# A change to a kernel

A Trainium2 kernel in raw Bass. Each change is traced through the code before it is run; then its result is given, and at the end why.

## The inputs

From the reference program:

~~~python
D_MODEL = 1024
BATCH = 1
SEQ = 1024
DEPTH = 1
GRID_W = 64
CTX_LEN = 256
EPS = 1e-6
ROPE_THETA = 10000.0
Q_BLOCK = 128
BRANCH_WIDTH = D_MODEL // 2
N_BRANCH = 3
DA_HEADS = 4
DA_V_DIM = BRANCH_WIDTH // DA_HEADS
DA_QK_DIM = DA_V_DIM // 2
POOL_WINDOWS = (2, 4, 8, 16)
POOL_GROUPS = 4
POOL_GROUP = BRANCH_WIDTH // POOL_GROUPS
WA_HEAD_DIM = 64
WA_HEADS = BRANCH_WIDTH // WA_HEAD_DIM
WA_KV_HEADS = 2
WA_GROUP = WA_HEADS // WA_KV_HEADS
WA_WINDOW = 128
WA_BLOCK = 128
D_FF = ((8 * D_MODEL + 3 * 256 - 1) // (3 * 256)) * 256
IN_SPLITS = (
    DA_HEADS * 2 * DA_QK_DIM,
    DA_HEADS * 2 * DA_QK_DIM,
    DA_HEADS * DA_V_DIM,
    BRANCH_WIDTH,
    WA_HEADS * WA_HEAD_DIM,
    WA_KV_HEADS * WA_HEAD_DIM,
    WA_KV_HEADS * WA_HEAD_DIM,
    N_BRANCH * D_MODEL,
)
kernel_name = 'hybrid_diffattn_pool_swa_adaln_block'
_drawn_inputs = setup_inputs
def setup_inputs(seed: int = 0) -> dict:
    key = jax.random.key(seed)
    ks = jax.random.split(key, 17)
    def nrm(k, shape, s):
        return jax.random.normal(k, shape, jnp.float32) * s
    return {
        'x': nrm(ks[0], (BATCH, SEQ, D_MODEL), 1.0),
        'c': nrm(ks[1], (BATCH, D_MODEL), 1.0),
        'ctx': nrm(ks[2], (BATCH, CTX_LEN, D_MODEL), 1.0),
        'c_ctx': nrm(ks[3], (D_MODEL,), 1.0),
        'w_ada': nrm(ks[4], (DEPTH, D_MODEL, 6 * D_MODEL), 0.5 * D_MODEL ** -0.5),
        'b_ada': nrm(ks[5], (DEPTH, 6 * D_MODEL), 0.02),
        'norm_g': 1.0 + nrm(ks[6], (DEPTH, 4, D_MODEL), 0.02),
        'w_in': nrm(ks[7], (DEPTH, D_MODEL, IN_WIDTH), D_MODEL ** -0.5),
        'da_lambda': nrm(ks[8], (DEPTH, 4, DA_QK_DIM), 0.1),
        'da_subln_g': 1.0 + nrm(ks[9], (DEPTH, DA_V_DIM), 0.02),
        'pool_w': nrm(ks[10], (DEPTH, POOL_GROUPS, POOL_GROUP, POOL_GROUP), POOL_GROUP ** -0.5),
        'pool_scale': 1.0 + nrm(ks[11], (DEPTH, BRANCH_WIDTH), 0.02),
        'wa_sink': nrm(ks[12], (DEPTH, WA_HEADS), 0.5),
        'w_branch': nrm(ks[13], (DEPTH, N_BRANCH, BRANCH_WIDTH, D_MODEL), BRANCH_WIDTH ** -0.5),
        'w_out': nrm(ks[14], (DEPTH, D_MODEL, D_MODEL), D_MODEL ** -0.5),
        'w_ffn_in': nrm(ks[15], (DEPTH, D_MODEL, 2 * D_FF), D_MODEL ** -0.5),
        'w_ffn_out': nrm(ks[16], (DEPTH, D_FF, D_MODEL), D_FF ** -0.5),
    }
def setup_inputs(seed=0):
    import zlib
    import numpy as np
    out = dict(_drawn_inputs(seed))
    spreads = {}
    factors = {'norm_g': 4.145, 'da_lambda': 5.024, 'da_subln_g': 8.0, 'pool_scale': 8.0, 'wa_sink': 8.0}
    for name, (base, spread) in spreads.items():
        noise = np.random.default_rng([zlib.crc32(name.encode()), seed]).standard_normal(out[name].shape)
        drawn = base * np.exp(spread * noise) if base else spread * noise
        out[name] = jnp.asarray(drawn.astype(out[name].dtype))
    for name, factor in factors.items():
        out[name] = (out[name] * factor).astype(out[name].dtype)
    return out
~~~

## The kernel

This version passes the check below. Parts that the changes do not touch are left out, as marked.

~~~python
import math
from contextlib import ExitStack
import numpy as np
import concourse.bass as bass
from concourse import mybir
F32 = mybir.dt.float32
F32R = mybir.dt.float32r
BF16 = mybir.dt.bfloat16
ALU = mybir.AluOpType
ACT = mybir.ActivationFunctionType
AX = mybir.AxisListType
P = 128
D = 1024
SEQ = 1024
CTX = 256
TOK = SEQ + CTX
KC = D // P
TL = SEQ // P
TT = TOK // P
HALF = 512
NH = SEQ // HALF
GRID_W = 64
# ... lines 23 to 40 left out
def parts_product(pe, out, stat, mov, first, last):
    (sh, sl), (mh, ml) = stat, mov
    pe.matmul(out, sh, mh, start=first, stop=False)
    pe.matmul(out, sh, ml, start=False, stop=False)
    return pe.matmul(out, sl, mh, start=False, stop=last)
class Chain:
    def __init__(self, eng, sem, base=0):
        self.eng, self.sem, self.base, self.n = eng, sem, base, 0
    def did(self, ins):
        ins.then_inc(self.sem, 1)
        self.n += 1
    def settle(self):
        self.eng.wait_ge(self.sem, self.base + self.n)
    def link(self, ins):
        self.did(ins)
        self.settle()
def prepare(nc, sem, banks, io, keep):
    h_hi, h_lo, ident, neg_lam, sub_g = keep["h_hi"], keep["h_lo"], keep["ident"], keep["neg_lam"], keep["sub_g"]
    AW = 256
    ADA, BUFS = 2 * D // AW, 4
    UN = [(c, k) for c in range(3) for k in range(KC)]
    with ExitStack() as ctx:
        sb = lambda n, s, d=F32: ctx.enter_context(nc.sbuf_tensor(n, s, d))
        xt = sb("xt", [P, TT, D])
        ada = [sb(f"ada{j}", [P, KC, AW]) for j in range(BUFS)]
        junk = sb("junk", [P, D])
        full = sb("full", [P, 4, HALF])
        row = sb("ada_row", [2, 2 * D])
        ROW_BANKS = 2 * D // HALF
        rows = keep["psum"][0:2, 4 * HALF:8 * HALF]
        cond = sb("cond", [P, 2, KC])
        econd = sb("econd", [P, 2, KC])
        silu = sb("silu", [P, KC, 2])
        ada_b = sb("ada_b", [P, 48])
        norm_g = sb("norm_g", [P, 4, KC])
        mod = sb("mod", [P, 2 * KC, 2])
        A = sb("A", [P, KC, 2])
        lamv = sb("lamv", [P, 4, HD])
        lamp = sb("lamp", [P, 2, HD])
        lamd = sb("lamd", [P, 4])
        ss = sb("ss", [P, TT])
        rs = sb("rs", [P, TT])
# ... lines 83 to 89 stand in the diff
        lam_dots, lam_exp = sem("pr_lam_dots"), sem("pr_lam_exp")
        CH = [range(0, 4), range(4, 8), range(8, 10)]
        block = ctx.enter_context(nc.Block())
        @block.sync
        def _(sp):
            for dst, src in ((cond, io["cT"]), (ada_b, io["b_adaT"]), (norm_g, io["norm_gT"]), (ident, io["ident"]),
                             (sub_g, io["sub_g"])):
                sp.dma_start(dst[:], src).then_inc(small_in, 16)
            sp.dma_start(lamv[:].rearrange("p a b -> p (a b)"),
                         io["da_lambda"].to_broadcast([P, 4 * HD])).then_inc(small_in, 16)
# ... lines 100 to 110 stand in the diff
            for j in range(2):
                sp.dma_start(keep["w_raw"][j][:], io["w_tok"][j]).then_inc(keep["w_in"][j], 16)
        @block.tensor
        def _(pe):
            pe.wait_ge(silu_ready, 1)
            for j in range(ADA):
                pe.wait_ge(ada_in[j % BUFS], 16 * (j // BUFS + 1))
                for k in range(KC):
# ... lines 119 to 135 stand in the diff
            act.activation(econd[:], cond[:], ACT.Exp, scale=-1.0).then_inc(e_ready, 1)
# ... lines 137 to 142 stand in the diff
                    act.wait_ge(sq_done, t)
                act.activation(junk[:], xt[:, t, :], ACT.Square, accum_out=ss[:, t:t + 1]).then_inc(sq_done, 1)
                if t == CH[t // 4][-1]:
                    act.wait_ge(mean_ready, t // 4 + 1)
                    act.activation(rs[:, t // 4 * 4:t + 1], ss[:, t // 4 * 4:t + 1], ACT.Sqrt).then_inc(rs_ready, 1)
            act.wait_ge(ab_ready, 2)
            for u, (c, k) in enumerate(UN):
                w = len(CH[c]) * P
                act.wait_ge(turned, u + 1)
                if u >= 4:
                    act.wait_ge(lo_ready[u % 2], u // 2 - 1)
                i = 1 if c == 2 else 0
                act.activation(full[:, u % 4, 0:w], banks[u % 4][:, 0:w], ACT.Identity, scale=A[:, k, i:i + 1],
                               bias=mod[:, k, i:i + 1]).then_inc(full_ready, 1)
        def low_part(eng, u, c, k):
            w, t0 = len(CH[c]) * P, CH[c][0] * P
            eng.wait_ge(hi_ready, u + 1)
            eng.tensor_tensor(h_lo[:, k, t0:t0 + w], full[:, u % 4, 0:w], h_hi[:, k, t0:t0 + w].bitcast(F32),
                              ALU.subtract).then_inc(lo_ready[u % 2], 1)
        @block.gpsimd
        def _(pool):
            for u, (c, k) in enumerate(UN):
                if u % 2:
                    low_part(pool, u, c, k)
        @block.vector
        def _(v):
            ch = Chain(v, dve)
            v.wait_ge(small_in, 96)
            v.wait_ge(e_ready, 1)
            ch.link(v.tensor_scalar(econd[:], econd[:], 1.0, None, ALU.add))
            ch.link(v.reciprocal(econd[:], econd[:]))
            v.tensor_tensor(silu[:].rearrange("p k c -> p c k"), cond[:], econd[:], ALU.mult).then_inc(silu_ready, 1)
            ch.link(v.tensor_tensor(keep["silu_x"][:], cond[:, 0, :], econd[:, 0, :], ALU.mult))
            for i in range(2):
                ins = v.tensor_tensor_reduce(out=lamp[:, i, :], in0=lamv[:, 2 * i, :], in1=lamv[:, 2 * i + 1, :],
                                             scale=1.0, scalar=0.0, op0=ALU.mult, op1=ALU.add,
                                             accum_out=lamd[:, i:i + 1])
            ins.then_inc(lam_dots, 1)
            v.wait_ge(lam_exp, 1)
# ... lines 182 to 199 stand in the diff
            ch.settle()
            for i in range(2):
# ... lines 202 to 207 stand in the diff
                if u % 2 == 0:
                    low_part(v, u, c, k)
def project(nc, sem, banks, io, keep):
    h_hi, h_lo, ident = keep["h_hi"], keep["h_lo"], keep["ident"]
    with ExitStack() as ctx:
        sb = lambda n, s, d=F32: ctx.enter_context(nc.sbuf_tensor(n, s, d))
        w_raw, w_in = keep["w_raw"], keep["w_in"]
        w_hi = [sb(f"w_hi{j}", [P, KC, GW], F32R) for j in range(2)]
        w_lo = [sb(f"w_lo{j}", [P, KC, GW], F32R) for j in range(2)]
        cosT, sinT = sb("cosT", [P, TL, HD]), sb("sinT", [P, TL, HD])
        raw = [sb(f"raw{j}", [P, GW]) for j in range(2)]
        rot = sb("rot", [P, UNITS, HD])
        swp = sb("swp", [P, UNITS, HD])
        cut = [sb(f"cut{j}", [P, UNITS, 2, HD], F32R) for j in range(2)]
        st = keep["st"]
        table_in = sem("pj_table_in")
# ... lines 224 to 232 left out
        def tiles(kind):
            return TL if kind == "q" else TT
        LOOP_KINDS, LAST_KINDS = ("kv", "kv"), ("kv", "q")
        LAST = 2
        def item(it, j, t):
            return (it * 2 + j) * TT + t
        def uses(it, j, t):
            return (it * 2 + j) * (TT // 2) + t // 2
# ... lines 241 to 269 left out
        def _(pe):
# ... lines 271 to 280 left out
            def turn_units(it, j, t, kind):
# ... lines 282 to 284 left out
                for u in range(units):
                    mm = pe.transpose(banks[4 + 2 * (t % 2) + u // 4][:, (u % 4) * P:(u % 4 + 1) * P],
                                      cut[t % 2][:, u, :, :].rearrange("p a d -> p (a d)").bitcast(F32), ident[:])
# ... lines 288 to 301 left out
        def _(act):
            def weight_hi(group, slot, k, landed):
                act.wait_ge(w_in[slot], landed)
                act.activation(w_hi[slot][:, k, :], w_raw[slot][:, k, :], ACT.Copy).then_inc(w_hi_ready, 1)
            def copy_units(it, j, t, kind):
# ... lines 307 to 311 left out
                ins = act.activation(st[t % 2][:, 0:n, :], banks[b][:, 0:n * P].rearrange("p (u n) -> p u n", n=P), ACT.Copy)
                if units > 4:
                    ins = act.activation(st[t % 2][:, 4:units, :],
                                         banks[b + 1][:, 0:(units - 4) * P].rearrange("p (u n) -> p u n", n=P), ACT.Copy)
                ins.then_inc(st_ready, 1)
            def turn(it, kinds, more):
                todo = [(j, t, kind) for j, kind in enumerate(kinds) for t in range(tiles(kind))]
                for i, (j, t, kind) in enumerate(todo):
# ... lines 320 to 323 left out
                    act.activation(raw[t % 2][:, col:GW], banks[(2 * j + t) % 4][:, col:GW], ACT.Copy).then_inc(raw_ready, 1)
                    if (j == 0 or more) and t < KC:
                        weight_hi(it * 2 + j + 1, 1 - j, t, 16 * (it + j + 1))
                    if j == 1 and not more and t < 2:
                        act.wait_ge(keep["f_in"][t], 16)
                        act.activation(keep["f_hi"][t][:], keep["f_raw"][t][:], ACT.Copy).then_inc(f_hi_ready, 1)
# ... lines 330 to 343 left out
        def weight_lo(eng, group, slot):
            for k in range(KC):
                eng.wait_ge(w_hi_ready, group * KC + k + 1)
                eng.tensor_tensor(w_lo[slot][:, k, :], w_raw[slot][:, k, :], w_hi[slot][:, k, :].bitcast(F32),
# ... lines 348 to 359 left out
        def _(v):
            def cut_tile(ch, it, j, t, kind):
                col, units, has_v = content(kind, t)
                src, c = raw[t % 2], cut[t % 2]
                v.wait_ge(raw_ready, item(it, j, t) + 1 + 4)
                v.wait_ge(turned, item(it, j, t) + 1)
                x = src[:, col:col + units * HD].rearrange("p (u d) -> p u d", d=HD)
# ... lines 367 to 379 left out
            OWN = 2 * (5 * TL + (TT - TL))
# ... lines 381 to 392 left out
def wide_product(pe, outs, stat, movs, first, last):
    sh, sl = stat
    for out, (mh, ml) in zip(outs, movs):
        pe.matmul(out, sh, mh, start=first, stop=False)
        pe.matmul(out, sh, ml, start=False, stop=False)
    for out, (mh, ml) in zip(outs, movs):
        mm = pe.matmul(out, sl, mh, start=False, stop=last)
    return mm
def features(nc, sem, banks, io, keep):
# ... lines 402 to 406 left out
    PAD = max(POOL_WINDOWS) // 2
# ... lines 408 to 410 left out
    with ExitStack() as ctx:
# ... lines 412 to 414 left out
        gst = [sb(f"gst{j}", [P, HALF]) for j in range(2)]
# ... lines 416 to 440 left out
        def _(sp):
            for dst, src in ((pw, io["pool_w"]), (pscale, io["pool_scaleT"]), (badaT, io["b_adaT"]), (ngT, io["norm_gT"])):
                sp.dma_start(dst[:], src).then_inc(small_in, 16)
# ... lines 444 to 450 left out
            def store_gate(f):
                for n in range(NH):
                    sp.wait_ge(gst_ready, (f - G) * NH + n + 1)
                    sp.dma_start(gates[f - G][:, n * HALF:(n + 1) * HALF], gst[n][:]).then_inc(gst_out[n], 16)
# ... lines 455 to 496 left out
        def _(pe):
            def tile(f, slot):
                pe.wait_ge(w_lo_ready, f + 1)
                pe.wait_ge(taken, f + 1)
                for k in range(KC):
                    mm = wide_product(pe, [banks[2 * slot + n][:, :] for n in range(NH)],
                                      (w_hi[slot][:, k, :], w_lo[slot][:, k, :]),
                                      [(h_hi[:, k, n * HALF:(n + 1) * HALF], h_lo[:, k, n * HALF:(n + 1) * HALF])
                                       for n in range(NH)], k == 0, k == KC - 1)
                mm.then_inc(acc_done, 1)
            def pool_tile(g):
# ... lines 508 to 512 left out
                wide_product(pe, [banks[4 + n][:, :] for n in range(NH)], (pw_hi[:, g, :], pw_lo[:, g, :]),
                             [(pl_hi[:, n * HALF:(n + 1) * HALF], pl_lo[:, n * HALF:(n + 1) * HALF])
# ... lines 515 to 526 left out
            def row_sums(i, first):
                for n in range(NH):
                    mm = pe.matmul(banks[first + n], ones[:], acc[:, 3 * i * D + n * HALF:3 * i * D + (n + 1) * HALF],
# ... lines 530 to 540 left out
        def _(act):
            def weight_hi(f, slot, landed):
                act.wait_ge(w_in[slot], landed)
                act.wait_ge(acc_done, f + 1)
                act.activation(w_hi[slot][:], w_raw[slot][:], ACT.Copy).then_inc(w_hi_ready, 1)
            def gate(f, slot):
                act.wait_ge(acc_done, f + 3)
                for n in range(NH):
                    act.wait_ge(gst_out[n], 16 * (f - G) + 16)
                    ins = act.activation(gst[n][:], banks[2 * slot + n][:, :], ACT.Sigmoid)
                    ins.then_inc(gst_ready, 1)
# ... lines 552 to 557 left out
            act.activation(pw_hi[:], pw[:], ACT.Copy).then_inc(pw_ready, 1)
            act.wait_ge(upad_clear, 1)
            for g in range(G):
# ... lines 561 to 563 left out
                act.activation(upad[:, PAD:PAD + SEQ], psum[:, 2 * HALF * (g % 2):2 * HALF * (g % 2 + 1)],
                               ACT.Copy).then_inc(u_ready, 1)
# ... lines 566 to 577 left out
        def weight_lo(eng, f, slot):
            eng.wait_ge(w_hi_ready, f + 1)
            eng.tensor_tensor(w_lo[slot][:], w_raw[slot][:], w_hi[slot][:].bitcast(F32), ALU.subtract).then_inc(w_lo_ready, 1)
# ... lines 581 to 586 left out
        def _(v):
# ... lines 588 to 597 left out
            def branch(g):
# ... lines 599 to 601 left out
                v.tensor_scalar(yb[:], psum[:, 4 * HALF:6 * HALF], pscale[:, g:g + 1], None, ALU.mult).then_inc(yb_ready, 1)
            for g, w in enumerate(POOL_WINDOWS):
                v.wait_ge(u_ready, g + 1)
                src, width, step, i = upad, SEQ + 2 * PAD, 1, 0
                while step < w:
                    dst = win[i]
                    ch.link(v.tensor_tensor(dst[:, 0:width - step], src[:, 0:width - step], src[:, step:width], ALU.add))
                    src, width, step, i = dst, width - step, 2 * step, 1 - i
                other = win[i]
                v.wait_ge(inv_in, 16 * (g + 1))
                ch.link(v.tensor_tensor(other[:, 0:SEQ], src[:, PAD - w // 2:PAD - w // 2 + SEQ], inv, ALU.mult))
# ... lines 613 to 621 left out
            with v.Fori(0, A_TURNS) as it:
                own = Chain(v, dve, it * (4 * (KC - 1)) + n0)
                for q in range(4):
# ... lines 625 to 627 left out
                    for k in range(1, KC):
                        ins = v.scalar_tensor_tensor(out=out, in0=piece[q % 2][:, k, :], scalar=silu_x[:, k:k + 1], in1=out,
                                                     op0=ALU.mult, op1=ALU.add)
                        if k < KC - 1:
                            own.link(ins)
                    ins.then_inc(piece_used, 1)
# ... lines 634 to 643 left out
            for i in range(2):
# ... lines 645 to 647 left out
                fin.link(v.tensor_tensor(out, psum[:, (6 - 2 * i) * HALF:(8 - 2 * i) * HALF], brow, ALU.add))
                v.tensor_tensor(out, out, grow, ALU.mult).then_inc(row_used, 1)
def load_head(io, sp, h, buffers, landed):
    q, k, ks, val = buffers
    src = io["stacks_da"][h]
    for dst, s in ((q[:], src[0:2, :, 0:SEQ]), (k[:], src[2:4])):
        sp.dma_start(dst.bitcast(F32), s.rearrange("s p n -> p s n")).then_inc(landed, 16)
    for a, b in ((0, HD), (HD, 0)):
        sp.dma_start(ks[a:a + HD].bitcast(F32), src[2:4, b:b + HD].rearrange("s p n -> p s n")).then_inc(landed, 16)
# ... lines 657 to 660 left out
def load_window_qk(io, sp, kv, buffers, landed):
    qs, k_st, k_sw = buffers
    k = io["stacks_wa"][2 + kv]
    for dst, a, b in ((k_st, 0, 0), (k_st, HD, HD), (k_sw, 0, HD), (k_sw, HD, 0)):
        for d0, s0, w in ((0, SEQ, CTX), (CTX, 0, SEQ)):
            sp.dma_start(dst[a:a + HD, d0:d0 + w].bitcast(F32), k[b:b + HD, s0:s0 + w]).then_inc(landed, 16)
    for n in range(WA_GROUP):
        h = kv * WA_GROUP + n
        src = io["stacks_wa"][h - 6 if h >= 6 else h + 4]
        sp.dma_start(qs[n // 2][:, n % 2, 0:SEQ].bitcast(F32), src[:, 0:SEQ]).then_inc(landed, 16)
def diff(nc, sem, banks, io, keep):
    psum, ident, neg_lam, o, ss = keep["psum"], keep["ident"], keep["neg_lam"], keep["o"], keep["o_ss"]
    TILES = 2 * TL
    LAG_TURN, LAG_AV = 2, 3
    COLS = [(0, HALF), (HALF, HALF), (2 * HALF, TOK - 2 * HALF)]
    with ExitStack() as ctx:
        sb = lambda n, s, d=F32: ctx.enter_context(nc.sbuf_tensor(n, s, d))
        heads = [keep["head0"], (sb("q_st1", [P, 2, SEQ], F32R), sb("k_st1", [P, 2, TOK], F32R), sb("k_sw1", [P, 2, TOK], F32R),
                                 sb("val1", [P, TT, P]))]
# ... lines 680 to 682 left out
        at = [sb(f"at{b}", [P, TT, P]) for b in range(2)]
        junk = sb("junk_d", [P, P])
# ... lines 685 to 691 left out
        a_ready, av_done, o_ready, sq_done, dve = sem("da_a"), sem("da_av"), sem("da_o"), sem("da_sq"), sem("da_dve")
        turned, free = ([sem(f"da_{n}{b}") for b in range(2)] for n in ("turned", "free"))
        RING = ("last", "low", "high")
        KEYS = {"low": range(0, 4), "high": range(4, 8), "last": range(8, TT)}
# ... lines 696 to 710 left out
        def _(pe):
# ... lines 712 to 727 left out
            def turn(it, t, i, what):
                b, bank = use(it, i, what)
                for n, k in enumerate(KEYS[what]):
                    mm = pe.transpose(bank[:, n * P:(n + 1) * P], a[t % 2][:, k * P:(k + 1) * P], ident[:])
                return b, mm
            def products(t, bank):
                for k in range(TT):
                    mm = pe.matmul(bank[:, 2 * P:3 * P], at[t % 2][:, k, :], val[t // TL][:, k, :], start=(k == 0), stop=(k == TT - 1))
# ... lines 736 to 763 left out
        def _(act):
            def exp(it, i, s):
# ... lines 766 to 769 left out
                act.activation(e[i % 2][s][:], psum[:, 3 * s * HALF:3 * s * HALF + TOK], ACT.Exp, scale=SCALE,
                               bias=neg_m[:, i % 2, s:s + 1], accum_out=sums[:, i % 2, s:s + 1]).then_inc(exp_done[s], 1)
            def copy_out(it, i, what):
# ... lines 773 to 775 left out
                act.activation(at[t % 2][:, tiles[0]:tiles[-1] + 1, :],
                               banks[6 + b].rearrange("p (k n) -> p k n", n=P), ACT.Copy).then_inc(free[b], 1)
            def copy_last(it, i):
# ... lines 779 to 781 left out
                if t >= 1:
                    act.activation(o[:, bass.ds(it * TILES + (t - 1), 1), :].rearrange("p a n -> p (a n)"),
                                   banks[6 + b][:, 2 * P:3 * P], ACT.Copy, scale=rec[:, (t - 1) % 4, 0:1]).then_inc(o_ready, 1)
                if t < TILES:
                    act.activation(at[t % 2][:, 8:TT, :], banks[6 + b][:, 0:2 * P].rearrange("p (k n) -> p k n", n=P), ACT.Copy)\
# ... lines 787 to 790 left out
            def square(it, t):
                col = it * TILES + t
                act.wait_ge(o_ready, it * TILES + t + 1)
                act.wait_ge(sq_done, it * TILES + t + 1)
                act.activation(junk[:], o[:, bass.ds(col, 1), :].rearrange("p a n -> p (a n)"), ACT.Square,
                               accum_out=ss[:, bass.ds(col, 1)]).then_inc(sq_done, 1)
            act.sem_inc(sq_done, 1)
# ... lines 798 to 814 left out
        def _(v):
            def maximum(ch, it, i, s):
                v.wait_ge(sc_done[s], it * TILES + i + 1)
                ch.link(v.tensor_reduce(mx[:, s:s + 1], psum[:, 3 * s * HALF:3 * s * HALF + TOK], AX.X, ALU.max))
# ... lines 819 to 846 left out
def window(nc, sem, banks, io, keep):
    psum, ident, y_hi, y_lo = keep["psum"], keep["ident"], keep["y_hi"], keep["y_lo"]
    o_da, ss, sub_g = keep["o"], keep["o_ss"], keep["sub_g"]
# ... lines 850 to 854 left out
    with ExitStack() as ctx:
        sb = lambda n, s, d=F32: ctx.enter_context(nc.sbuf_tensor(n, s, d))
        q_st, k_st, k_sw = window_buffers(keep)
        val = sb("wval", [P, TT, HD])
# ... lines 859 to 870 left out
        ss_ready, root_ready, rms_ready, on_ready, ya_hi_ready = (
            sem(f"wa_{n}") for n in ("ss", "root", "rms", "on", "ya_hi"))
# ... lines 873 to 878 left out
        def squares(u):
            todo = [(s, k) for s in range(2) for k in range(len(tiles_of(u)))]
            return [todo[n:n + 4] for n in range(0, len(todo), 4)]
        STEPS = UN + 3
        ring = {}
        for i in range(STEPS):
            if 0 <= i - 2 < UN:
                ring["av", i - 2, 0] = len(ring)
            if 0 <= i - 1 < UN:
                for part in range(len(squares(i - 1))):
# ... lines 889 to 898 left out
        def ya_part(part, kv, g):
            return part[0][:, bass.ds(kv * 2 + g // NH, 1), g % NH * HALF:(g % NH + 1) * HALF].rearrange("p a q -> p (a q)")
        block = ctx.enter_context(nc.Block())
        @block.sync
        def _(sp):
            def load_v(kv):
                v = io["vals"][DA_HEADS].rearrange("t p (g d) -> g p t d", g=WA_KV)[kv]
                sp.dma_start(val[:, 2:TT, :], v[:, 0:TL, :]).then_inc(v_in, 16)
                sp.dma_start(val[:, 0:2, :], v[:, TL:TT, :]).then_inc(v_in, 16)
# ... lines 908 to 924 left out
        def _(pe):
# ... lines 926 to 929 left out
            def scores(kv, u):
# ... lines 931 to 935 left out
                for s in range(2):
                    pe.wait_ge(exp_done[s], kv * UN + u + 1)
                    q = q_st[pair][:, s, blk * P:(blk + 1) * P]
                    pe.matmul(banks[2 * s][:, CTX:HALF], q, k_st[:, 0:CTX], start=True, stop=False)
                    pe.matmul(banks[2 * s][:, CTX:HALF], q, k_sw[:, 0:CTX], start=False, stop=True)
# ... lines 941 to 946 left out
            def turn(kv, u):
                for s in range(2):
                    pe.wait_ge(exp_done[s], kv * UN + u + 2)
                for part, todo in enumerate(squares(u)):
                    b, bank = use(kv, "turn", u, part)
                    for n, (s, k) in enumerate(todo):
                        mm = pe.transpose(bank[:, n * P:(n + 1) * P], e[u % 2][s][:, k * P:(k + 1) * P], ident[:])
                    mm.then_inc(turned[b], 1)
            def products(kv, u):
                if u == 0:
                    pe.wait_ge(v_in, V_DMAS * kv + V_DMAS)
                for part in range(len(squares(u))):
# ... lines 959 to 967 left out
            def out(kv, u):
                pe.wait_ge(o_ready, kv * UN + u + 1)
                b, bank = use(kv, "out", u)
                pe.transpose(bank[:, 0:P], o[u % 2][:].rearrange("p s d -> p (s d)"), ident[:]).then_inc(turned[b], 1)
            def turn_da(kv, g):
                pe.wait_ge(on_ready, kv * GROUPS + g + 1)
                b, bank = use(kv, "da", g)
                for n in range(4):
                    mm = pe.transpose(bank[:, n * P:(n + 1) * P], on[g % 2][:, n, :], ident[:])
# ... lines 977 to 991 left out
        def _(act):
            def exp(kv, u, s):
# ... lines 994 to 997 left out
                if u >= 2:
                    b, used = slot(kv, "turn", u - 2, len(squares(u - 2)) - 1)
                    act.wait_ge(turned[b], used + 1)
                act.activation(e[u % 2][s][:, 0:keys], psum[:, 2 * s * HALF + CTX:2 * s * HALF + CTX + keys], ACT.Exp, scale=SCALE,
                               bias=neg_m[:, u % 2, s:s + 1], accum_out=sums[:, u % 2, s:s + 1]).then_inc(exp_done[s], 1)
# ... lines 1003 to 1005 left out
            def copy_out(kv, u):
                b, used = slot(kv, "turn", u, 0)
                act.wait_ge(turned[b], used + 1)
                act.activation(pt[u % 2][:, 0, 0:4, :], banks[4 + b].rearrange("p (k n) -> p k n", n=P), ACT.Copy)\
                   .then_inc(free[b], 1)
            def output_hi(kv, u):
                b, used = slot(kv, "out", u)
                act.wait_ge(turned[b], used + 1)
                dst = y_hi[2][:, bass.ds(kv * 2 + u % 2, 1), u // 2 * P:(u // 2 + 1) * P].rearrange("p a q -> p (a q)")
                act.activation(dst, banks[4 + b][:, 0:P], ACT.Copy).then_inc(yc_hi_ready, 1)
            act.wait_ge(ss_ready, 1)
            act.activation(ss[:], ss[:], ACT.Sqrt).then_inc(root_ready, 1)
            act.wait_ge(const_in, 32)
            act.activation(mask_r[:], mask, ACT.Copy).then_inc(const_ready, 1)
            act.activation(ident_r[:], ident[:], ACT.Copy).then_inc(const_ready, 1)
            for s in range(2):
                act.sem_inc(exp_done[s], 1)
            def da_hi(kv, g):
                b, used = slot(kv, "da", g)
                act.wait_ge(turned[b], used + 1)
                act.activation(ya_part(y_hi, kv, g), banks[4 + b], ACT.Copy, scale=sub_g[:, 0:1]).then_inc(ya_hi_ready, 1)
# ... lines 1027 to 1040 left out
        def _(pool):
# ... lines 1042 to 1049 left out
            with pool.Fori(0, WA_KV) as kv:
                for g in range(GROUPS):
                    pool.wait_ge(ya_hi_ready, kv * GROUPS + g + 1)
                    col = kv * (4 * GROUPS) + 4 * g
                    nc.gpsimd.tensor_tensor(on[g % 2][:], o_da[:, bass.ds(col, 4), :],
                                            ss[:, bass.ds(col, 4)].unsqueeze(2).to_broadcast([P, 4, P]), ALU.mult)\
                      .then_inc(on_ready, 1)
        @block.vector
        def _(v):
            def maximum(ch, kv, u, s):
                keys = len(tiles_of(u)) * P
                v.wait_ge(sc_done[s], kv * UN + u + 1)
                ch.link(v.tensor_reduce(mx[:, s:s + 1], psum[:, 2 * s * HALF + CTX:2 * s * HALF + CTX + keys], AX.X, ALU.max))
# ... lines 1063 to 1083 left out
            def copy_out(kv, u, part):
                b, used = slot(kv, "turn", u, part)
                v.wait_ge(turned[b], used + 1)
                for n0, s, k0, cnt in split_runs(squares(u)[part]):
                    ins = v.tensor_copy(pt[u % 2][:, s, k0:k0 + cnt, :],
                                        banks[4 + b][:, n0 * P:(n0 + cnt) * P].rearrange("p (k n) -> p k n", n=P))
                ins.then_inc(free[b], 1)
# ... lines 1091 to 1102 left out
            v.tensor_scalar(ss[:], ss[:], 1.0 / DA_V, EPS, ALU.mult, ALU.add).then_inc(ss_ready, 1)
            v.wait_ge(root_ready, 1)
            v.reciprocal(ss[:], ss[:]).then_inc(rms_ready, 1)
# ... lines 1106 to 1111 left out
            with v.Fori(0, WA_KV) as kv:
                ch = Chain(v, dve, kv * OWN + 1)
                for i in range(STEPS):
# ... lines 1115 to 1120 left out
                    if 0 <= i - 1 < UN:
                        for part in range(1, len(squares(i - 1))):
# ... lines 1123 to 1138 left out
def merge(nc, sem, banks, io, keep):
# ... lines 1140 to 1142 left out
    with ExitStack() as ctx:
# ... lines 1144 to 1168 left out
        def _(pe):
            def tile(t, j, phase):
                pe.wait_ge(w_lo_ready, t + 1)
                for i in range(3):
                    r = (3 * phase + i) % 4
                    pe.wait_ge(taken, t * 3 + i + 1)
                    for k in range(BC):
                        mm = wide_product(pe, [banks[2 * r + n] for n in range(NH)],
                                          (w_hi[j][:, i, k, :], w_lo[j][:, i, k, :]),
                                          [(y_hi[i][:, k, n * HALF:(n + 1) * HALF], y_lo[i][:, k, n * HALF:(n + 1) * HALF])
# ... lines 1179 to 1184 left out
        def _(act):
            with act.Fori(0, TURNS) as it:
                for j in range(2):
                    act.wait_ge(w_in[j], it * 16 + 16)
                    act.wait_ge(acc_done, (it * 2 + j) * 3 + 1)
                    act.activation(w_hi[j][:], w_raw[j][:], ACT.Copy).then_inc(w_hi_ready, 1)
        def weight_lo(eng, t, j):
            eng.wait_ge(w_hi_ready, t + 1)
            eng.tensor_tensor(w_lo[j][:], w_raw[j][:], w_hi[j][:].bitcast(F32), ALU.subtract).then_inc(w_lo_ready, 1)
# ... lines 1194 to 1200 left out
        def _(v):
# ... lines 1202 to 1206 left out
            with v.Fori(0, TURNS // 2) as it:
                ch = Chain(v, dve, it * OWN)
                for q in range(4):
# ... lines 1210 to 1212 left out
                    for i in range(3):
                        r = (3 * q + i) % 4
                        v.wait_ge(acc_done, t * 3 + i + 8)
                        ins = v.tensor_tensor(out if i == 0 else tmp[:], psum[:, 2 * r * HALF:2 * (r + 1) * HALF],
                                              g[q % 2][:, i, :], ALU.mult)
                        ins.then_inc(taken, 1)
# ... lines 1219 to 1225 left out
def residual(nc, sem, banks, io, keep):
    psum, ident, m, h_hi, h_lo = keep["psum"], keep["ident"], keep["m"], keep["h2_hi"], keep["h2_lo"]
    A2, B2, row = keep["A2"], keep["B2"], keep["gate_row"]
    RAW = 4
    with ExitStack() as ctx:
# ... lines 1231 to 1235 left out
        junk, xn = sb("o_junk", [P, D], BF16), sb("o_xn", [P, D])
        full = sb("o_full", [P, KC, P])
        w_raw = [w[:] for w in keep["stage"]] + [xn[:], full[:].rearrange("p k q -> p (k q)")]
        ss, rs = sb("o_ss", [P, 2, 2]), sb("o_rs", [P, 2, 2])
        x_in, x_out = ([sem(f"rs_{n}{j}") for j in range(2)] for n in ("x_in", "x_out"))
        w_hi_ready, w_lo_ready, m_hi_ready, m_lo_ready = (sem(f"rs_{n}") for n in ("w_hi", "w_lo", "m_hi", "m_lo"))
        acc_done, ss_ready, mean_ready, root_ready, taken = (sem(f"rs_{n}") for n in ("acc", "ss", "mean", "root", "taken"))
# ... lines 1243 to 1245 left out
        def _(sp):
# ... lines 1247 to 1253 left out
            for t in range(TL):
# ... lines 1255 to 1257 left out
                sp.dma_start(x[t % 2][:], io["x"][t * P:(t + 1) * P, :]).then_inc(x_in[t % 2], 16)
# ... lines 1259 to 1268 left out
        def _(pe):
            def turn(t):
# ... lines 1271 to 1273 left out
                for k in range(KC):
                    mm = pe.transpose(turned_x(t, k), xn[:, k * P:(k + 1) * P], ident[:])
                mm.then_inc(turned, 1)
            for t in range(TL):
# ... lines 1278 to 1280 left out
                for k in range(KC):
                    if t == 0:
                        pe.wait_ge(w_lo_ready, k + 1)
                    for n in range(NH):
                        mm = parts_product(pe, banks[2 * (t % 2) + n], (m_hi[t % 2][:, k, :], m_lo[t % 2][:, k, :]),
                                           (w_hi[:, k, n * HALF:(n + 1) * HALF], w_lo[:, k, n * HALF:(n + 1) * HALF]),
# ... lines 1287 to 1292 left out
        def _(act):
            def cut_m(t):
                if t >= 2:
                    act.wait_ge(acc_done, t - 1)
                act.activation(m_hi[t % 2][:], m[:, :, t * P:(t + 1) * P], ACT.Copy).then_inc(m_hi_ready, 1)
            def cut_ff(j):
                act.wait_ge(acc_done, TL - 1 + j)
                act.wait_ge(keep["i_in"][j], 16)
                act.activation(m_hi[j][:], w_raw[j].rearrange("p (k c) -> p k c", c=P), ACT.Copy).then_inc(m_hi_ready, 1)
# ... lines 1302 to 1308 left out
            for k in range(KC):
                act.wait_ge(w_in[k % RAW], 16 * (k // RAW + 1))
                act.activation(w_hi[:, k, :], w_raw[k % RAW], ACT.Copy).then_inc(w_hi_ready, 1)
            cut_m(1)
            for t in range(TL):
                acc = psum[:, 2 * (t % 2) * HALF:2 * (t % 2 + 1) * HALF]
# ... lines 1315 to 1317 left out
                act.activation(junk[:], acc, ACT.Square, accum_out=ss[:, t % 2, 0:1]).then_inc(ss_ready, 1)
                act.wait_ge(mean_ready, 2 * t + 1)
                act.activation(rs[:, t % 2, 0:1], ss[:, t % 2, 0:1], ACT.Sqrt).then_inc(root_ready, 1)
# ... lines 1321 to 1328 left out
                act.activation(junk[:], x[t % 2][:], ACT.Square, accum_out=ss[:, t % 2, 1:2]).then_inc(ss_ready, 1)
                act.wait_ge(mean_ready, 2 * t + 2)
                act.activation(rs[:, t % 2, 1:2], ss[:, t % 2, 1:2], ACT.Sqrt).then_inc(root_ready, 1)
# ... lines 1332 to 1347 left out
        def _(v):
# ... lines 1349 to 1360 left out
            for t in range(TL):
                acc = psum[:, 2 * (t % 2) * HALF:2 * (t % 2 + 1) * HALF]
                root = lambda i: rs[:, t % 2, i:i + 1]
                v.wait_ge(ss_ready, 2 * t + 1)
                v.tensor_scalar(ss[:, t % 2, 0:1], ss[:, t % 2, 0:1], 1.0 / D, EPS, ALU.mult, ALU.add).then_inc(mean_ready, 1)
# ... lines 1366 to 1369 left out
                ch.link(v.scalar_tensor_tensor(out=xn[:], in0=acc, scalar=root(0), in1=row[:], op0=ALU.mult, op1=ALU.mult))
                v.sem_inc(taken, 1)
                v.wait_ge(x_in[t % 2], 16 * (t // 2 + 1))
                v.tensor_tensor(x[t % 2][:], x[t % 2][:], xn[:], ALU.add).then_inc(x_ready, 1)
                v.wait_ge(ss_ready, 2 * t + 2)
                v.tensor_scalar(ss[:, t % 2, 1:2], ss[:, t % 2, 1:2], 1.0 / D, EPS, ALU.mult, ALU.add).then_inc(mean_ready, 1)
# ... lines 1376 to 1387 left out
def ffn_in(nc, sem, banks, io, keep):
# ... lines 1389 to 1391 left out
    with ExitStack() as ctx:
# ... lines 1393 to 1395 left out
        act_g = [sb(f"i_act{j}", [P, HALF]) for j in range(2)]
# ... lines 1397 to 1410 left out
        def _(pe):
            with pe.Fori(0, TURNS) as it:
                for b in range(DEPTH):
# ... lines 1414 to 1416 left out
                    for k in range(KC):
                        mm = wide_product(pe, [banks[2 * b + n] for n in range(NH)],
                                          (w_hi[b % 2][:, k, :], w_lo[b % 2][:, k, :]),
                                          [(h_hi[:, k, n * HALF:(n + 1) * HALF], h_lo[:, k, n * HALF:(n + 1) * HALF])
# ... lines 1421 to 1423 left out
        def _(act):
            def weight_hi(b, slot, landed):
                act.wait_ge(w_in[slot], landed)
                act.wait_ge(acc_done, b + 1)
                act.activation(w_hi[slot][:], w_raw[slot], ACT.Copy).then_inc(w_hi_ready, 1)
# ... lines 1429 to 1442 left out
        def weight_lo(eng, b, slot):
            eng.wait_ge(w_hi_ready, b + 1)
            eng.tensor_tensor(w_lo[slot][:], w_raw[slot], w_hi[slot][:].bitcast(F32), ALU.subtract).then_inc(w_lo_ready, 1)
# ... lines 1446 to 1463 left out
def ffn_out(nc, sem, banks, io, keep):
    psum, f, w_raw, w_in = keep["psum"], keep["f"], keep["stage"], keep["u_in"]
    T = 4
# ... lines 1467 to 1469 left out
    with ExitStack() as ctx:
# ... lines 1471 to 1475 left out
        row = sb("late_row", [P, D])
        junk = sb("u_junk", [P, D], BF16)
        ss = sb("u_ss", [P, 2 * T])
        x_in, row_in = [sem(f"fo_x_in{t}") for t in range(T)], sem("fo_row_in")
        w_hi_ready, w_lo_ready, f_hi_ready, f_lo_ready, acc_k, acc_done = (
            sem(f"fo_{n}") for n in ("w_hi", "w_lo", "f_hi", "f_lo", "acc_k", "acc"))
        ss_ready, mean_ready, root_ready, y_ready, out_ready, stored, dve = (
            sem(f"fo_{n}") for n in ("ss", "mean", "root", "y", "out", "stored", "dve"))
# ... lines 1484 to 1499 left out
        def _(sp):
            sp.dma_start(row[:], io["late_row"].to_broadcast([P, D])).then_inc(row_in, 16)
            def load_x(c, t):
                if c:
                    sp.wait_ge(out_ready, (c - 1) * T + t + 1)
                sp.dma_start(x[t][:], io["x_mid"][c * T + t]).then_inc(x_in[t], 16)
# ... lines 1506 to 1562 left out
        def _(act):
            def cut(c, k, q):
# ... lines 1565 to 1568 left out
                act.activation(w_hi[j][:], w_raw[S % 2][:], ACT.Copy).then_inc(w_hi_ready, 1)
                act.activation(f_hi[j][:], f[:, k, c * HALF:(c + 1) * HALF], ACT.Copy).then_inc(f_hi_ready, 1)
            def norms(c):
                for t in range(T):
# ... lines 1573 to 1576 left out
                    act.activation(junk[:], psum[:, 2 * t * HALF:2 * (t + 1) * HALF], ACT.Square,
                                   accum_out=ss[:, n:n + 1]).then_inc(ss_ready, 1)
                    act.wait_ge(mean_ready, n + 1)
                    act.activation(ss[:, n:n + 1], ss[:, n:n + 1], ACT.Sqrt).then_inc(root_ready, 1)
# ... lines 1581 to 1583 left out
        def _(pool):
# ... lines 1585 to 1589 left out
            def add(c):
                for t in range(T):
                    n = c * T + t
                    pool.wait_ge(y_ready, n + 1)
                    pool.wait_ge(x_in[t], 16 * (c + 1))
# ... lines 1595 to 1597 left out
        def _(v):
# ... lines 1599 to 1604 left out
            def scale(c):
                v.wait_ge(row_in, 16)
                for t in range(T):
# ... lines 1608 to 1610 left out
                    v.tensor_scalar(one, one, 1.0 / D, EPS, ALU.mult, ALU.add).then_inc(mean_ready, 1)
# ... lines 1612 to 1618 left out
def tables():
    f = np.float32
    rows = SEQ // GRID_W
    row = np.repeat(np.arange(rows, dtype=f), GRID_W)
# ... lines 1623 to 1664 left out
def program(nc, io, upto=99):
    with ExitStack() as ctx:
        lasting = lambda name: ctx.enter_context(nc.semaphore(name))
        taken = []
        def sem(name):
            taken.append(nc.alloc_semaphore(name=name))
            return taken[-1]
        tensor = lambda stack, n, s, d=F32, side="left": stack.enter_context(nc.sbuf_tensor(n, s, d, side=side))
        psum = ctx.enter_context(nc.psum_tensor("psum", [P, 8 * HALF], F32))
        banks = [psum[:, i * HALF:(i + 1) * HALF] for i in range(8)]
# ... lines 1675 to 1749 left out
~~~

## The check

Each version is built for the chip and then run in the instruction-level simulator with its race detector on. The run must end, and the outputs must be finite and agree with the reference within bounds. A version can fail by a data race, a semaphore race, a deadlock, NaN or inf, wrong values, a read of memory that it has not written, or a refusal by the build. The simulator fills memory that was never written with NaN and refuses most reads of bytes that still belong to an earlier tile. The race detector takes semaphore waits and drains, with what follows from them, as order. Queue order serves between TensorE's matmuls and transposes, except in the row-tile case below; on another engine it does not order a compute instruction's write after an earlier compute instruction's read, whatever the distance. It also counts as data races, when nothing orders them, two engines on one PSUM bank and 32-partition quadrant, reads included; two matmuls from different row tiles of one tiling mode into one bank and quadrant; and two Pool instructions in which different Q7 cores both read or both write the same 16 partitions, the cores being counted from each operand's start partition. A wait on an engine's compute instruction covers its earlier compute instructions. Most reads of SBUF or PSUM bytes last written under another tensor's name are refused, padding included.

## Change 1, to the kernel above

~~~diff
--- before.py
+++ after.py
@@ -83,7 +83,7 @@
         small_in, x_in = sem("pr_small_in"), [sem(f"pr_x_in{j}") for j in range(3)]
         ada_in = [sem(f"pr_ada_in{j}") for j in range(BUFS)]
         e_ready, silu_ready, ada_used, ab_ready = sem("pr_e"), sem("pr_silu"), sem("pr_ada_used"), sem("pr_ab")
-        row_ready, ada_turned = sem("pr_row"), sem("pr_ada_turned")
+        row_ready, ada_turned = [sem(f"pr_row{j}") for j in range(2)], sem("pr_ada_turned")
         sq_done, mean_ready, rs_ready, xn_ready = sem("pr_sq"), sem("pr_mean"), sem("pr_rs"), sem("pr_xn")
         turned, full_ready, hi_ready, dve = sem("pr_turned"), sem("pr_full"), sem("pr_hi"), sem("pr_dve")
         lo_ready = [sem(f"pr_lo{j}") for j in range(2)]
@@ -100,11 +100,12 @@
             xv = io["x"].rearrange("(t p) d -> p t d", p=P)
             cv = io["ctx"].rearrange("(t p) d -> p t d", p=P)
             av = io["w_ada"].rearrange("(k p) n -> p k n", p=P)
-            sp.dma_start(xt[:, 0:4, :], xv[:, 0:4, :]).then_inc(x_in[0], 16)
             for j in range(ADA):
                 if j >= BUFS:
                     sp.wait_ge(ada_used, j - BUFS + 1)
                 sp.dma_start(ada[j % BUFS][:], av[:, :, j * AW:(j + 1) * AW]).then_inc(ada_in[j % BUFS], 16)
+                if j == 2:
+                    sp.dma_start(xt[:, 0:4, :], xv[:, 0:4, :]).then_inc(x_in[0], 16)
                 if j == ADA - 3:
                     sp.dma_start(xt[:, 4:8, :], xv[:, 4:8, :]).then_inc(x_in[1], 16)
             sp.dma_start(xt[:, 8:10, :], cv).then_inc(x_in[2], 16)
@@ -119,17 +120,27 @@
                     mm = pe.matmul(rows[:, j * AW:(j + 1) * AW], silu[:, k, :], ada[j % BUFS][:, k, :], start=(k == 0),
                                    stop=(k == KC - 1))
                 mm.then_inc(ada_used, 1)
-            pe.wait_ge(row_ready, ROW_BANKS)
-            for n in range(2 * KC):
-                mm = pe.transpose(banks[4][:, 2 * n:2 * n + 2], row[:, n * P:(n + 1) * P], ident[0:2, 0:2])
-            mm.then_inc(ada_turned, 1)
+            def turn_ada():
+                for j in range(2):
+                    pe.wait_ge(row_ready[j], ROW_BANKS // 2)
+                for n in range(2 * KC):
+                    mm = pe.transpose(banks[4][:, 2 * n:2 * n + 2], row[:, n * P:(n + 1) * P], ident[0:2, 0:2])
+                mm.then_inc(ada_turned, 1)
             for u, (c, k) in enumerate(UN):
+                if u == 4:
+                    turn_ada()
                 pe.wait_ge(xn_ready, [4, 8, 10][c])
                 if u >= 4:
                     pe.wait_ge(full_ready, u - 3)
                 for j, t in enumerate(CH[c]):
                     mm = pe.transpose(banks[u % 4][:, j * P:(j + 1) * P], xt[:, t, k * P:(k + 1) * P], ident[:])
                 mm.then_inc(turned, 1)
+        def copy_rows(eng, first):
+            for j in range(first, ROW_BANKS, 2):
+                eng.wait_ge(ada_used, (j + 1) * HALF // AW)
+                dst, src = row[:, j * HALF:(j + 1) * HALF], banks[4 + j][0:2, :]
+                ins = eng.activation(dst, src, ACT.Copy) if first else eng.tensor_copy(dst, src)
+                ins.then_inc(row_ready[first], 1)
         @block.scalar
         def _(act):
             act.wait_ge(small_in, 96)
@@ -137,6 +148,8 @@
             act.wait_ge(lam_dots, 1)
             act.activation(lamd[:, 2:4], lamd[:, 0:2], ACT.Exp).then_inc(lam_exp, 1)
             for t in range(TT):
+                if t == CH[2][0]:
+                    copy_rows(act, 1)
                 if t in (0, 4, 8):
                     act.wait_ge(x_in[t // 4], 16)
                 if t:
@@ -182,18 +195,17 @@
             ch.did(v.scalar_tensor_tensor(out=neg_lam[:], in0=lamd[:, 3:4], scalar=-LAM_INIT, in1=lamd[:, 2:3],
                                           op0=ALU.add, op1=ALU.subtract))
             ch.link(v.tensor_scalar(sub_g[:], sub_g[:], 1.0 - LAM_INIT, None, ALU.mult))
-            for c in range(3):
+            def normalize(c):
                 a, b = CH[c][0], CH[c][-1] + 1
                 v.wait_ge(sq_done, b)
                 v.tensor_scalar(ss[:, a:b], ss[:, a:b], 1.0 / D, EPS, ALU.mult, ALU.add).then_inc(mean_ready, 1)
                 v.wait_ge(rs_ready, c + 1)
                 ch.link(v.reciprocal(rs[:, a:b], rs[:, a:b]))
-                if c == 2:
-                    for j in range(ROW_BANKS):
-                        v.wait_ge(ada_used, (j + 1) * HALF // AW)
-                        v.tensor_copy(row[:, j * HALF:(j + 1) * HALF], banks[4 + j][0:2, :]).then_inc(row_ready, 1)
                 for t in CH[c]:
                     v.tensor_scalar(xt[:, t, :], xt[:, t, :], rs[:, t:t + 1], None, ALU.mult).then_inc(xn_ready, 1)
+            normalize(0)
+            normalize(1)
+            copy_rows(v, 0)
             v.wait_ge(ada_turned, 1)
             for i in range(2):
                 ch.did(v.tensor_tensor(mod[:, :, i], banks[4][:, i:4 * KC:2], ada_b[:, 0:2 * KC], ALU.add))
@@ -202,6 +214,8 @@
                 v.scalar_tensor_tensor(out=A[:, :, i], in0=mod[:, KC:2 * KC, i], scalar=1.0, in1=norm_g[:, 0, :],
                                        op0=ALU.add, op1=ALU.mult).then_inc(ab_ready, 1)
             for u, (c, k) in enumerate(UN):
+                if u == KC:
+                    normalize(2)
                 w, t0 = len(CH[c]) * P, CH[c][0] * P
                 v.wait_ge(full_ready, u + 1)
                 v.tensor_copy(h_hi[:, k, t0:t0 + w], full[:, u % 4, 0:w]).then_inc(hi_ready, 1)
~~~

### Trace

1. The diff, hunk by hunk.
- Hunk 1: `row_ready` becomes a list of two semaphores, `pr_row0` and `pr_row1`.
- Hunk 2: the load of `xt[:, 0:4, :]` (`x_in[0]`) moves behind the third `ada` load.
- Hunk 3: the 16 small transposes into bank 4 become `turn_ada()`, called at `u == 4`; `copy_rows(eng, first)` copies PSUM banks 4 to 7 into `row`, even ones on one engine, odd ones on another.
- Hunk 4: the scalar engine calls `copy_rows(act, 1)` at `t == CH[2][0]`, which is 8.
- Hunk 5: the vector loop over `c` becomes `normalize(c)`; calls 0 and 1 come first, then `copy_rows(v, 0)`, then the wait on `ada_turned`.
- Hunk 6: `normalize(2)` moves into the vector unit loop at `u == KC`, which is 8.

2. Hunk 2, the loads. `ADA` is 2·1024/256 = 8 and `BUFS` is 4. For j = 0, 1, 2 no `ada_used` wait is met, so the `xt` load follows without blocking. At j = 4 the queue waits `ada_used >= 1`, which needs `silu_ready` and `ada_in[0] >= 16`, neither of which depends on `xt`. The semaphore `x_in[0]` still gets one 16. Does the later x load stall anything in a cycle? The tensor engine's `ada` loop reads no `xt`, so it does not.

3. Hunk 3, `copy_rows`. `ROW_BANKS` is 2048/512 = 4. With `first` = 0: j = 0 waits `ada_used >= 2` and reads bank 4; j = 2 waits 6 and reads bank 6. With `first` = 1: j = 1 waits 4 and reads bank 5; j = 3 waits 8 and reads bank 7. Each bank takes two 256-column groups, so the wait value is exactly the last group in that bank. Could an engine read a bank that TensorE still writes? After `ada_used` 2, the matmuls go on to banks 5 to 7, and the transposes of u = 0..3 use banks 0 to 3. The two reading engines never share a bank. `eng.activation(..., ACT.Copy)` and `tensor_copy` from fp32 PSUM to fp32 SBUF are legal operands; the Trainium skill's PSUM page lets both engines read PSUM.

4. `turn_ada()` waits `row_ready[0] >= 2` and `row_ready[1] >= 2`. Each semaphore is incremented by one engine only, twice, so the value 2 has one meaning. The transposes then overwrite bank 4 columns 0 to 31; the vector read of bank 4 finished before `row_ready[0]` reached 2. `row` is fully written, 4 × 512 columns on partitions 0 and 1. No race here.

5. Does `turn_ada` at u = 4 get its inputs? TensorE passes u = 0..3 on `xn_ready >= 4`, given by `normalize(0)`. It then needs `row_ready[0]`, incremented by vector after `normalize(1)`, and `row_ready[1]`, incremented by scalar at t = 8. Scalar reaches t = 8 after its t = 7 step, `act.wait_ge(mean_ready, 2)`, which `normalize(1)` gives after `sq_done >= 8`. Vector passes `normalize(1)` on `rs_ready >= 2`, which the t = 7 Sqrt gives. All of these are met, so `ada_turned` is incremented, vector computes `mod` and `A`, and `ab_ready` reaches 2.

6. Hunk 4, the rest of scalar's t loop. At t = 8 it waits `x_in[2] >= 16` and `sq_done >= 8`, then issues Square. `CH[2][-1]` is 9, so t = 8 has no Sqrt. At t = 9 it waits `sq_done >= 9` and squares, bringing `sq_done` to 10. Then `if t == CH[t // 4][-1]` holds, and the line is `act.wait_ge(mean_ready, t // 4 + 1)`, that is `mean_ready >= 3`. Only after that wait come `act.wait_ge(ab_ready, 2)` and the unit loop that increments `full_ready`.

7. Who gives the third `mean_ready`? The only increment is in `normalize`, on the `tensor_scalar` of `ss`. Calls 0 and 1 give 2. The third is `normalize(2)`, placed under `if u == KC` in vector's unit loop, so vector must first finish u = 0..7. Its first trip, u = 0, holds `v.wait_ge(full_ready, u + 1)`, that is `full_ready >= 1`.

8. Who gives `full_ready` 1? The only increment is scalar's `act.activation(full[:, u % 4, 0:w], ...)` in its loop over `UN`, which stands after the whole t loop. So scalar at t = 9 waits for `mean_ready` 3 from vector, and vector at u = 0 waits for `full_ready` 1 from scalar. Is there an escape, such as an unseen increment of either semaphore? Every line of `prepare` on these two queues is either printed or in the diff; `normalize` is the sole source of `pr_mean`, and scalar's Identity activation the sole source of `pr_full`. No other engine increments them. The cycle is closed.

9. Would the old order have avoided it? The old loop ran `c` = 0, 1, 2 before vector entered its unit loop, so `mean_ready` reached 3 while scalar was at t = 9. The new order defers the vector half of chunk 2 past u = 7 and leaves the scalar half in front of u = 0.

10. The other engines at the stop. TensorE finishes `turn_ada`, then at u = 4 passes `xn_ready >= 4` and blocks on `full_ready >= 1`. Pool's `low_part` for u = 1 waits `hi_ready >= 2`, which vector has not given. The sync queue has issued its loads, and its `ada_used` waits are met. Nothing left can move.

11. Hunk 5, for a race met earlier. `normalize(1)` scales `xt[:, 4:8, :]` after `sq_done >= 8`, so scalar's reads are over; tiles 8 and 9 squared meanwhile are other bytes. `ss` and `rs` are taken in disjoint columns per chunk, with `mean_ready` and `rs_ready` between the engines. `Chain` counts follow program order, so the `settle()` before `A` still covers the two `mod` adds. Nothing fails before the stop.

12. Weighing. The row copies, banks 4 to 7 and the split semaphores hold. The fault is the wait cycle between `act.wait_ge(mean_ready, 3)` at t = 9 and `v.wait_ge(full_ready, 1)` at u = 0. It depends on no timing and is met on every schedule. The forecast is a deadlock in `prepare`.

Verdict before the run: it deadlocks (chance of passing: 2 in 100).

### Result

The version deadlocked.

~~~text
DeadlockException: Deadlock detected!
simulate(): machine quiescent with 38 timeline(s) still parked — deadlock:
  core 0 I-190: parked on SemWait { wait: SyncWait { sync_type: semaphore, id: 122, ant_name: Some("pr_full"), wait_mode: sem_ge_imm, wait_value: Some(1), wait_reg: None }, receive_overhead_ns: 29 }
  core 0 I-329: parked on SemWait { wait: SyncWait { sync_type: semaphore, id: 118, ant_name: Some("pr_mean"), wait_mode: sem_ge_imm, wait_value: Some(3), wait_reg: None }, receive_overhead_ns: 8 }
  core 0 I-402: parked on SemWait { wait: SyncWait { sync_type: semaphore, id: 123, ant_name: Some("pr_hi"), wait_mode: sem_ge_imm, wait_value: Some(2), wait_reg: None }, receive_overhead_ns: 35 }
[cut]
~~~

## Trying a fix

Steps 6 to 8 found it: `I-329` on `pr_mean` 3 is the scalar wait at t = 9, and `I-190` on `pr_full` 1 the vector wait at u = 0. `I-402` on `pr_hi` 2 is Pool, as in step 10. The rest is cut. Scalar's chunk 2 must be deferred too.

~~~diff
--- before.py
+++ after.py
@@ -148,7 +148,5 @@
             act.wait_ge(lam_dots, 1)
             act.activation(lamd[:, 2:4], lamd[:, 0:2], ACT.Exp).then_inc(lam_exp, 1)
-            for t in range(TT):
-                if t == CH[2][0]:
-                    copy_rows(act, 1)
+            def square(t):
                 if t in (0, 4, 8):
                     act.wait_ge(x_in[t // 4], 16)
@@ -159,6 +157,12 @@
                     act.wait_ge(mean_ready, t // 4 + 1)
                     act.activation(rs[:, t // 4 * 4:t + 1], ss[:, t // 4 * 4:t + 1], ACT.Sqrt).then_inc(rs_ready, 1)
+            for t in range(CH[2][0]):
+                square(t)
+            copy_rows(act, 1)
             act.wait_ge(ab_ready, 2)
             for u, (c, k) in enumerate(UN):
+                if u == KC:
+                    for t in CH[2]:
+                        square(t)
                 w = len(CH[c]) * P
                 act.wait_ge(turned, u + 1)
~~~

Scalar now gives `full_ready` 8 before its squares of tiles 8 and 9, so vector can reach `normalize(2)` and return `mean_ready` 3. TensorE needs `xn_ready` 10 only at u = 16. All semaphore totals stay, no space is added, and `normalize(2)` writes tiles 8 and 9 while units read 4 to 7. `ab_ready` 2 still follows `turn_ada()`, fed by both row copies. A race hidden behind the deadlock is the remaining risk. Chance of passing: 90 in 100.

The patched version passed the check.

The pass bears out the cycle and shows no second fault behind it; the patched version was not run on a chip. The patch cures the fault and keeps the deferral of `normalize(2)`. Scalar gives up squaring tiles 8 and 9 ahead of its units, and at u = 8 it waits for vector. One reading goes too far: "`I-190` on `pr_full` 1 the vector wait at u = 0". TensorE at u = 4 asks for the same value, and the message names no engine.

## Why change 1 failed

The deciding rule comes from the code: each queue runs in order, so an increment that stands behind an unmet wait is never given. Before the change, vector had no unit work in front of its half of chunk 2, which protected scalar's last wait of the t loop. A chip would hang too (not run): the Trainium skill's page on debugging hangs names unsatisfiable semaphore waits as a cause.

The trace in hindsight. The forecast was right. Steps 6 to 8 decided it and hold, among them step 8's claim that the lines of `prepare` on the two queues are all shown. The message as printed names no race or refusal in the row copies or `turn_ada`, and the patched version keeps those parts: `copy_rows(act, 1)` still runs after scalar's t = 7 step and before its wait on `ab_ready`.

To carry over. When one engine's half of a two-engine handshake is moved into a later loop, check where the partner's half stands: here the patched version puts both halves of chunk 2 at the same unit in the two queues.
